# A change to a kernel

A Trainium2 kernel in raw Bass. Each change is traced through the code before it is run; then its result is given, and at the end why.

## The inputs

From the reference program:

~~~python
D_MODEL = 1024
BATCH = 1
SEQ = 512
DEPTH = 1
HEAD_DIM = 64
NSA_HEADS = 8
NSA_KV_HEADS = 2
NSA_REP = NSA_HEADS // NSA_KV_HEADS
CMP_LEN = 32
CMP_STRIDE = 16
CMP_HIDDEN = 256
SLC_LEN = 64
SLC_COUNT = 16
WINDOW = 512
DSA_HEADS = 8
KV_LATENT = 128
IDX_HEADS = 8
IDX_DIM = 64
IDX_TOPK_MAX = 256
N_HEADS_TOTAL = NSA_HEADS + DSA_HEADS
MIX_WIDTH = N_HEADS_TOTAL * HEAD_DIM
N_BUCKETS = 32
BUCKET_EXACT = 16
BUCKET_MAX_DIST = 128
N_EXPERTS = 32
TOP_K = 4
D_EXPERT = D_MODEL
SWIGLU_LIMIT = 7.0
SWIGLU_ALPHA = 1.702
MOE_BLOCK = 128
Q_BLOCK = 128
SLC_Q_BLOCK = 32
FORCE_SCORE = 1e4
LN_EPS = 1e-5
RMS_EPS = 1e-6
DEEPNORM_ALPHA = (2 * DEPTH) ** 0.25
DEEPNORM_BETA = (8 * DEPTH) ** -0.25
IN_COLS = sum(IN_SPLITS)
kernel_name = 'hybrid_nsa_dsa_moe_deepnorm_block'
~~~

The reference program's inputs, by name, type and shape:

~~~text
x: float32 [1, 512, 1024]
c: float32 [1, 1024]
w_ada: float32 [1, 1024, 6144]
b_ada: float32 [1, 6144]
w_in: float32 [1, 1024, 2528]
cmp_k_pos: float32 [1, 32, 64]
cmp_k_w1: float32 [1, 2048, 256]
cmp_k_w2: float32 [1, 256, 64]
cmp_v_pos: float32 [1, 32, 64]
cmp_v_w1: float32 [1, 2048, 256]
cmp_v_w2: float32 [1, 256, 64]
ckv_gain: float32 [1, 128]
kidx_gain: float32 [1, 64]
kidx_bias: float32 [1, 64]
w_uk: float32 [1, 8, 128, 64]
w_uv: float32 [1, 8, 128, 64]
nsa_out_gain: float32 [1, 512]
dsa_out_gain: float32 [1, 512]
rel_bias: float32 [32, 16]
w_out: float32 [1, 1024, 1024]
ln1_gain: float32 [1, 1024]
ln1_bias: float32 [1, 1024]
w_router: float32 [1, 1024, 32]
b_router: float32 [1, 32]
w_gate: float32 [1, 32, 1024, 1024]
b_gate: float32 [1, 32, 1024]
w_up: float32 [1, 32, 1024, 1024]
b_up: float32 [1, 32, 1024]
w_down: float32 [1, 32, 1024, 1024]
b_down: float32 [1, 32, 1024]
ln2_gain: float32 [1, 1024]
ln2_bias: float32 [1, 1024]
~~~

## The kernel

This version passes the check below. Parts that the changes do not touch are left out, as marked.

~~~python
import math
from contextlib import ExitStack
import concourse.bass as bass
import numpy as np
from concourse import mybir
T = 512
D = 1024
P = 128
QT = T // P
KC = D // P
DH = 64
NH = 8
# ... lines 13 to 32 left out
N_VS, N_VW, N_GATE, N_CKV, N_KI, N_WI = 0, 128, 256, 280, 408, 472
SLC, WIN, DSA = 0, 1, 2
STEPS = [(b, p, q) for p in range(4) for q in range(QT) for b in (SLC, WIN)]
STEPS += [(DSA, p, q) for p in range(4, NH) for q in range(QT)]
NS = len(STEPS)
CP = 32
NKK = 56
GT = 32
# ... lines 41 to 43 left out
C_ID, C_TRI, C_IOTA, C_CMASK, C_CAUS, C_TV, C_W = 0, 128, 256, 384, 512, 640, 644
M_J, M_IOTA, M_TIE, M_THR, M_K, M_PAR, M_E, M_W = 0, 1, 33, 66, 82, 210, 338, 339
FIRST_A, FIRST_B = 0, 1
def build_layer(nc, a, out):
    f32, bf16, i32, u32 = mybir.dt.float32, mybir.dt.bfloat16, mybir.dt.int32, mybir.dt.uint32
# ... lines 49 to 51 left out
    with ctx:
        def sb(name, shape, dt=f32):
            return ctx.enter_context(nc.sbuf_tensor(name, shape, dt))
        def sem(name):
            return ctx.enter_context(nc.semaphore(name))
        arena = sb("arena", [P, 48, D])
        ring = arena[:, 0:24, :]
        att = arena[:, 24:40, :].rearrange("p a b -> p (a b)")
        hT = arena[:, 40:44, :].rearrange("p a (c t) -> p (a c) t", t=T)
        pa = arena[:, 44:48, :].rearrange("p a b -> p (a b)")
        ringf = ring[:, :, :].rearrange("p a b -> p (a b)")
# ... lines 63 to 85 left out
        mixT = hT
# ... lines 87 to 99 left out
        sq = part(14208, 4, T)
        sqs = [sq[:, 0, :], sq[:, 2, :]]
        cst = sb("cst", [P, C_W])
        ident = cst[:, C_ID:C_ID + P]
# ... lines 104 to 108 left out
        small = misc[:, 0:600]
# ... lines 110 to 114 left out
        og = small[:, 52:60]
# ... lines 116 to 122 left out
        usum, umin = small[:, 280:376], small[:, 376:472]
        rsum = small[:, 472:568]
        max8 = small[:, 568:576]
        cnt, need = small[:, 576:577], small[:, 577:578]
        kin = work.rearrange("p (q n) -> p q n", q=QT)
        w2 = ringf[:, 20224:20480].rearrange("p (s f d) -> p s f d", s=2, f=2)
        wukv = ringf[:, 20480:21504].rearrange("p (s h d) -> p s h d", s=2, h=NH)
# ... lines 130 to 154 stand in the diff
        cb = cbias[:, :, :].rearrange("p a b -> p (a b)")
# ... lines 156 to 158 left out
        iota4 = moe_cst[:, M_IOTA:M_IOTA + GT].unsqueeze(1).to_broadcast([P, 4, GT])
        TGk = cb[:, 365:377].bitcast(bf16).rearrange("p (q n) -> p q n", q=QT)
        base_i, ends_i, done7_i = cb[:, 377:409].bitcast(i32), cb[:, 445:448].bitcast(i32), cb[:, 413:445].bitcast(i32)
# ... lines 162 to 164 left out
        G2 = cst[:, 256:512]
# ... lines 166 to 196 left out
        def GU(b, k, m):
            return arena[:, 24 * b + 2 * k + m, :]
        def DN(b, q, c):
# ... lines 200 to 205 stand in the diff
        acc_rows = acc_d.rearrange("(t j) n -> t (j n)", j=4)
        bias_d = nc.dram_tensor("expert_bias", (4 * NE, 768), f32).ap()
        bias_rows_d = bias_d.rearrange("(e j) n -> e j n", j=4)
        loads = {}
        def loaded(name):
            if name not in loads:
                loads[name] = sem("ld_" + name)
            return loads[name]
# ... lines 214 to 243 left out
        s_ttr = sem("biased_ready")
        s_exp = sem("exp_ready")
        s_nrm = sem("probs_ready")
        s_T = sem("probs_transposed")
# ... lines 248 to 268 stand in the diff
        s_wd = [sem(f"down{q}_loaded") for q in range(4)]
# ... lines 270 to 274 left out
        s_xe = sem("rows_transposed")
# ... lines 276 to 307 left out
        def _(sp):
# ... lines 309 to 315 stand in the diff
                load(f"ada{n // 2}", ada_half[n], a["w_ada"][0, :, c0:c0 + 512].rearrange("(k p) n -> p k n", p=P))
            load("cst", cst[:, :], a["k_cst"])
            load("tab", onehot, a["k_onehot"])
            load("tab", tab[0:N_BUCKETS, :], a["rel_bias"])
            with nc.allow_non_contiguous_dma(reason="small vectors with features on partitions"):
                load("bada", cT, a["c"].rearrange("b (k p) -> p (b k)", p=P))
# ... lines 322 to 329 left out
            with nc.allow_non_contiguous_dma(reason="small vectors with features on partitions"):
# ... lines 331 to 333 left out
                for half in range(2):
                    hs = slice(half * DH, (half + 1) * DH)
# ... lines 336 to 346 left out
            sp.wait_ge(loaded("tab"), 48)
# ... lines 348 to 352 left out
            def masters_after(p):
                sp.wait_ge(s_ttr, 2 * last_step(p) + 2)
# ... lines 355 to 368 left out
            for m in range(2):
                load("w1", w1[1][:, :, m, :], a["cmp_v_w1"][0].rearrange("(k m p) f -> p m k f", m=2, p=P)[:, m])
            sp.wait_ge(s_proj, NPJ)
# ... lines 372 to 377 stand in the diff
            masters_after(0)
            sp.wait_ge(s_quart, 2)
# ... lines 380 to 382 left out
            sp.wait_ge(s_quart, 3)
# ... lines 384 to 388 left out
            def gate_up_load(k, e, first, m):
                dst = arena[:, row_of(first, 2 * k + m), :]
                if type(first) is not int:
                    dst = dst.rearrange("p a n -> p (a n)")
                src = a["w_up" if m else "w_gate"][0, e].rearrange("a (p k) n -> k p (a n)", k=KC)[k]
                sp.dma_start(dst, src).then_inc(s_wg[k], 16)
            def down_load(q, e, first):
                rows2 = slice(first + 16 + 2 * q, first + 18 + 2 * q) if type(first) is int else ds(first + (16 + 2 * q), 2)
                src = a["w_down"][0, e].rearrange("a (p q c) n -> q p (a c) n", q=4, c=2)[q]
                sp.dma_start(arena[:, rows2, :], src).then_inc(s_wd[q], 16)
            def bias_load(sem_, c0, c1, e, b):
                dst = brow[1:P:GT, b, c0:c1]
                if type(b) is not int:
                    dst = dst.rearrange("p a n -> p (a n)")
                sp.dma_start(dst, bias_rows_d[e, :, c0:c1].rearrange("a j n -> (a j) n")).then_inc(sem_, 16)
            eA, eB = slice(FIRST_A, FIRST_A + 1), slice(FIRST_B, FIRST_B + 1)
            sp.wait_ge(s_quart, 4)
# ... lines 406 to 408 left out
            sp.wait_ge(s_quart, 5)
            for g in range(NG):
# ... lines 411 to 423 stand in the diff
            masters_after(5)
            sp.wait_ge(s_T, NS)
            load("x", x1, a["x"].rearrange("b (q p) n -> p (b q) n", p=P))
            sp.wait_ge(s_PV, NS)
            sp.wait_ge(s_ss, 2)
            sp.wait_ge(loaded("b_exp"), 48)
# ... lines 430 to 436 left out
            def rows_out(q):
                sp.wait_ge(s_h2, q + 1)
                sp.dma_start(h2_rows[q * P:(q + 1) * P, :], h2[:, q % 2, :]).then_inc(s_h2st[q % 2], 16)
# ... lines 440 to 447 left out
            sp.wait_ge(s_mix, 8)
# ... lines 449 to 454 left out
            for k in range(4, KC):
                sp.wait_ge(s_wg[k], 32)
                for m in range(2):
# ... lines 458 to 464 stand in the diff
                sp.wait_ge(s_h2st[n], 32)
# ... lines 466 to 476 left out
            with sp.Fori(2, NE) as x:
# ... lines 478 to 481 left out
                first = b * 24
# ... lines 483 to 496 left out
                for q in range(4):
# ... lines 498 to 500 left out
                        sp.wait_ge(s_dn, done * 3 + q)
# ... lines 502 to 509 stand in the diff
            for q in range(QT):
# ... lines 511 to 514 left out
        def _(pool):
            pool.wait_ge(loaded("cst"), 16)
            nc.gpsimd.memset(cone, 1.0)
            nc.gpsimd.memset(ones, 1.0)
            nc.gpsimd.tensor_copy(identb[:, :], ident).then_inc(s_idb, 1)
            pool.wait_ge(s_X, 16 * 8)
            pool.wait_ge(loaded("small"), 16 * 14)
            nc.gpsimd.memset(blk_pads, 0.0).then_inc(s_blk, 1)
            for s in range(2):
                for g in range(NG):
                    base = X[:, s, g, :]
                    for lh in range(2):
                        v = base[:, 16 * lh:16 * lh + 496].rearrange("p (c l m) -> p l c m", l=8, m=2)[:, :, :, 0]
                        nc.gpsimd.tensor_tensor(
                            blk[s][:, 2 * lh:2 * lh + 2, :, CP * g:CP * g + NCMP], v.rearrange("p (a b) c -> p a b c", b=4),
                            pos2[:, s, 8 * lh:8 * lh + 8].rearrange("p (a b) -> p a b", b=4).unsqueeze(3).to_broadcast([P, 2, 4, NCMP]),
                            ALU.add).then_inc(s_blk, 1)
            own = [0]
            def link(ins):
# ... lines 534 to 544 stand in the diff
                own_sq = sqs[n] if first else sq[:, 2 * n + 1, :]
                if first:
                    nc.gpsimd.tensor_tensor(own_sq, mixT[:, p, :], mixT[:, p, :], ALU.mult).then_inc(s_sq, 1)
                    return
                nc.gpsimd.tensor_tensor(own_sq, mixT[:, p, :], mixT[:, p, :], ALU.mult).then_inc(s_sq, 1)
                if p == NH - 1:
                    return
                pool.wait_ge(s_sq, 7 * n + 2 * (p % 4))
                nc.gpsimd.tensor_tensor(sqs[n], sqs[n], own_sq, ALU.add).then_inc(s_sq, 1)
                pool.wait_ge(s_sq, 7 * n + 2 * (p % 4) + 1)
            pool.wait_ge(s_cTev, 2)
            for p in range(NH - 1):
                squares(p)
# ... lines 558 to 565 stand in the diff
            link(nc.gpsimd.tensor_tensor(sh2r, sh2r, yt[:, 0, :], ALU.add))
            nc.gpsimd.tensor_scalar(ln1g, ln1g, ALPHA, None, ALU.mult)
            nc.gpsimd.tensor_scalar(ln1b, ln1b, ALPHA, None, ALU.mult).then_inc(s_ab, 1)
# ... lines 569 to 577 stand in the diff
                if free is not None:
# ... lines 579 to 613 left out
        def _(pe):
            pe.wait_ge(loaded("tab"), 32)
# ... lines 616 to 623 left out
            pe.wait_ge(loaded("x"), 16)
            pe.wait_ge(loaded("cst"), 16)
# ... lines 626 to 637 left out
            for k in range(KC):
                if k % 2 == 0:
                    pe.wait_ge(loaded(f"ada{k // 2}"), 16)
# ... lines 641 to 643 left out
            last.then_inc(s_quart, 1)
# ... lines 645 to 658 left out
            def after_projection(i):
# ... lines 660 to 707 left out
                if i == 19:
                    pe.wait_ge(s_gTev, 1)
                    pe.wait_ge(s_kvev, 8)
                    pe.wait_ge(loaded("small"), 16 * 14)
# ... lines 712 to 721 left out
            for i, (tr, where, _dst) in enumerate(proj):
                if i in (0, 4, 8, 12, 16):
                    pe.wait_ge(loaded(f"w_in{i // 4}"), 16 * sum(w_in_part(m[1]) == i // 4 for m in W_IN_MOVES))
# ... lines 725 to 744 left out
            def quarters_part(i, m):
                if m == 0:
                    pe.wait_ge(loaded(f"ada{i}"), 48)
                    pe.wait_ge(s_qev, i + 1)
                for k in (2 * m, 2 * m + 1):
                    for j in range(4):
                        last = nc.tensor.matmul(bank[7][32 * j:32 * j + 32, 0:256], siluc[:, k:k + 1].to_broadcast([P, 32]),
                                                ada_half[2 * i + j // 2][:, k, (j % 2) * 256:(j % 2 + 1) * 256],
# ... lines 753 to 780 stand in the diff
                    pe.wait_ge(s_cN, g + 1)
# ... lines 782 to 789 stand in the diff
                        pe.wait_ge(s_cTev, 1)
                    quarters_part(n // 4, n % 4)
            def logits(s):
# ... lines 793 to 797 left out
                for half in range(2):
                    u = 2 * s + half
                    if u >= 3:
                        pe.wait_ge(s_ttr, u - 2)
                    if masked:
                        nc.tensor.matmul(bank[u % 3][:, 0:n], identb[:, :], selm[:, q - 1, 0:n], start=True, stop=False)
                for half in range(2):
                    hs = half_of(half)
# ... lines 806 to 809 left out
                    nc.tensor.matmul(bank[(2 * s + half) % 3][:, 0:n], lhs, rhs, start=not masked, stop=True).then_inc(s_S, 1)
            def transposes(s):
                q = STEPS[s][2]
                pe.wait_ge(s_nrm, 2 * s + 2)
                if s:
                    pe.wait_ge(s_Tev, s)
# ... lines 816 to 819 left out
            def outputs(s):
                b, p, q = STEPS[s]
                pe.wait_ge(s_Tev, s + 1)
# ... lines 823 to 825 left out
                if begins and p >= 2:
                    pe.wait_ge(s_oev, p - 1)
                for kb in range(q + 1):
                    for half in range(2):
                        if b == DSA:
                            v = vd[:, kb, (2 * (p - 4) + half) * DH:(2 * (p - 4) + half + 1) * DH]
                        else:
                            c0 = (N_VS if b == SLC else N_VW) + half * DH
# ... lines 834 to 844 left out
            for s in range(NS + 3):
                if s < NS:
                    logits(s)
                beside(s)
                if 0 <= s - 2 < NS:
# ... lines 850 to 859 stand in the diff
                    pe.wait_ge(s_rTev, 2 * q)
                for k in range(KC):
                    last = nc.tensor.transpose(bank[5 + k // 4][:, (k % 4) * P:(k % 4 + 1) * P], h2[:, q % 2, k * P:(k + 1) * P], ident)
# ... lines 863 to 866 left out
# ... lines 867 to 899 stand in the diff
# ... lines 900 to 932 left out
            def gate_up(b, k, landed):
# ... lines 934 to 938 left out
                last.then_inc(s_a if k == KC - 1 else s_gu, 1)
# ... lines 940 to 956 left out
            pe.wait_ge(loaded("cst"), 48)
# ... lines 958 to 1008 left out
        def _(act):
            act.wait_ge(loaded("bada"), 32)
            nc.scalar.activation(siluc, cT, ACT.Sigmoid).then_inc(s_silu, 1)
            act.wait_ge(s_quart, 1)
            nc.scalar.activation(ada_rows1, bank[7][:, :], ACT.Copy).then_inc(s_qev, 1)
# ... lines 1014 to 1018 left out
            def projected(i):
                act.wait_ge(s_proj, i + 1)
                dst = proj[i][2]
                src = bank[i % 4][:, 0:dst.shape[-1]]
                sc = pj_scale(i)
                nc.scalar.activation(dst, src, ACT.Copy, scale=1.0 if sc is None else sc).then_inc(s_pev[1], 1)
# ... lines 1025 to 1030 left out
            def after_projection(i):
                if i == 3:
# ... lines 1033 to 1036 left out
                    nc.scalar.activation(rs4, rs4, ACT.Sqrt).then_inc(s_sqrt, 1)
                    nc.scalar.activation(rk4, rk4, ACT.Sqrt).then_inc(s_sqrt, 1)
                if i == 7:
                    act.wait_ge(s_ctr, 1)
                    act.wait_ge(loaded("small"), 16 * 14)
                    nc.scalar.activation(ckvT, bank[4][:, :], ACT.Copy, scale=ckvg).then_inc(s_cev, 1)
# ... lines 1043 to 1046 left out
                if i in (13, 17):
                    for j in range(4):
                        act.wait_ge(s_kv, j + 1 if i == 13 else j + 5)
                        nc.scalar.activation((kdT if i == 13 else vd)[:, j, :], bank[4 + j][:, :], ACT.Copy).then_inc(s_kvev, 1)
# ... lines 1051 to 1059 left out
                if i == 18:
                    act.wait_ge(s_gT, 1)
                    nc.scalar.activation(geluT, bank[4][:, 0:256].rearrange("p (f n) -> p f n", f=2), ACT.Copy).then_inc(s_gTev, 1)
                if i == 19:
                    act.wait_ge(s_cmp, 1)
                    nc.scalar.activation(kcmpT[:, :], bank[5][:, 0:CP], ACT.Copy)
                    nc.scalar.activation(vc4, bank[4][:, 0:P].rearrange("p (g d) -> p g d", g=NG), ACT.Copy).then_inc(s_cmpev, 1)
# ... lines 1067 to 1070 left out
            def pair_out(p):
                if p < 4:
                    act.wait_ge(s_O, p + 1)
# ... lines 1074 to 1082 stand in the diff
                    act.wait_ge(s_cSub, g + 1)
                    nc.scalar.activation(Pc[g], Pc[g], ACT.Exp, scale=-1.0).then_inc(s_cExp, 1)
                if s in (7, 9):
# ... lines 1086 to 1093 stand in the diff
            for s in range(NS + 2):
                if s < NS:
                    n = (STEPS[s][2] + 1) * P
                    for u in (2 * s, 2 * s + 1):
                        act.wait_ge(s_ttr, u + 1)
# ... lines 1099 to 1101 left out
                if s >= 2:
                    n = (STEPS[s - 2][2] + 1) * P
                    act.wait_ge(s_T, s - 1)
# ... lines 1105 to 1115 stand in the diff
                    act.wait_ge(s_rl, q)
                for n in range(2):
                    nc.scalar.activation(h2T[:, 4 * n:4 * n + 4, :], bank[5 + n][:, :].rearrange("p (k t) -> p k t", k=4), ACT.Copy).then_inc(s_rTev, 1)
            for q in range(QT):
# ... lines 1120 to 1122 left out
                nc.scalar.activation(lnr[:, 0, q:q + 1], lnr[:, 0, q:q + 1], ACT.Sqrt).then_inc(s_lr, 1)
            h2T_evac(2)
            for q in range(QT):
                if q == QT - 1:
# ... lines 1127 to 1136 stand in the diff
                nc.scalar.activation(sig, gcl, ACT.Sigmoid, scale=1.702).then_inc(s_sig, 1)
# ... lines 1138 to 1147 left out
            def link(ins):
                own[0] += 1
                ins.then_inc(chain_s["act"], 1)
                act.wait_ge(chain_s["act"], own[0])
            def root(q, scale):
                nc.scalar.activation(lnr[:, 0, q:q + 1], lnr[:, 0, q:q + 1], ACT.Sqrt, scale=scale).then_inc(s_lr, 1)
# ... lines 1154 to 1164 left out
        def _(dve):
            own = [0]
            def link(ins):
                own[0] += 1
                ins.then_inc(chain_s["dve"], 1)
                dve.wait_ge(chain_s["dve"], own[0])
            dve.wait_ge(loaded("tab"), 32)
# ... lines 1172 to 1181 left out
            nc.vector.tensor_copy(cbias[:, 41:NKK, :], bank[7][:, 128:136].unsqueeze(1).to_broadcast([P, NKK - 41, NH])).then_inc(s_cbsb, 1)
            dve.wait_ge(s_ada, 1)
            dve.wait_ge(loaded("bada"), 32)
# ... lines 1185 to 1194 left out
            for i in range(0, 8, 2):
                dve.wait_ge(s_proj, i + 1)
                dst = proj[i][2]
                src = bank[i % 4][:, 0:dst.shape[-1]]
                nc.vector.tensor_copy(dst, src).then_inc(s_pev[0], 1)
# ... lines 1200 to 1255 left out
            def topk_round(n):
# ... lines 1257 to 1270 left out
                nc.vector.tensor_scalar(selm[:, q - 1, 0:w], sc, -BIG, BIG, ALU.mult, ALU.add).then_inc(s_sel, 1)
            dve.wait_ge(loaded("tab"), 48)
# ... lines 1273 to 1280 left out
            def biased(s, half):
                b, p, q = STEPS[s]
                n, u = (q + 1) * P, 2 * s + half
                if half == 0:
                    dve.wait_ge(loaded(f"master{p % 2}"), 32 * (p // 2 + 1))
# ... lines 1286 to 1290 left out
                nc.vector.tensor_tensor_reduce(out=Sb[:, s % 4, half, 0:n], in0=bank[u % 3][:, 0:n],
                                               in1=biases, scale=1.0, scalar=3e38,
                                               op0=ALU.add, op1=ALU.min, accum_out=umin[:, u:u + 1]).then_inc(s_ttr, 1)
# ... lines 1294 to 1321 left out
            def cmp_weight(g):
                link(nc.vector.scalar_tensor_tensor(cm[:, 2, :, :], cm[:, 1, :, :], 0.0, cm[:, 1, :, :], ALU.is_equal, ALU.add))
                link(nc.vector.reciprocal(cm[:, 3, :, :], cm[:, 2, :, :]))
                gates = gsig[:, :, 12 * g:12 * g + 12].rearrange("p q (j b) -> p q j b", b=3)[:, :, :, 0]
# ... lines 1326 to 1341 stand in the diff
                if s in (3, 5):
# ... lines 1343 to 1350 stand in the diff
                if s >= 1:
                    dve.wait_ge(s_exp, 2 * s)
                    own[0] += 1
                    nc.vector.reciprocal(rsum[:, 2 * s - 2:2 * s], usum[:, 2 * s - 2:2 * s]).then_inc(chain_s["dve"], 1)
                    r_done = own[0]
                if s < NS:
                    biased(s, 1)
# ... lines 1358 to 1375 stand in the diff
                link(last)
                link(nc.vector.bn_aggr(lnmv[:, q, :], lnst[:, q, :].rearrange("p (a b) -> p a b", a=2)))
                return nc.vector.tensor_scalar(lnr[:, 0, q:q + 1], lnmv[:, q, 1:2], 1e-5, None, ALU.add)
            def choice(q):
# ... lines 1380 to 1386 left out
                nc.vector.tensor_scalar(rsm[:, 2, q:q + 1], rsm[:, 1, q:q + 1], -1.0, float(TOPK_EXP), ALU.mult, ALU.add)
                link(nc.vector.tensor_tensor_scan(cum4[:, q, :], cone[:, 0:NE], eq4[:, q, :], 0.0, ALU.mult, ALU.add))
                link(nc.vector.scalar_tensor_tensor(cum4[:, q, :], cum4[:, q, :], rsm[:, 2, q:q + 1], eq4[:, q, :], ALU.is_le, ALU.mult))
# ... lines 1390 to 1406 stand in the diff
                statistics(t, q).then_inc(s_lv, 1)
                dve.wait_ge(s_lr, q + 1)
# ... lines 1409 to 1414 stand in the diff
                link(nc.vector.tensor_tensor(h2[:, q % 2, :], t, sc2r, ALU.mult))
                nc.vector.tensor_tensor(h2[:, q % 2, :], h2[:, q % 2, :], sh2r, ALU.add).then_inc(s_h2, 1)
                if q == 1:
                    dve.wait_ge(loaded("w_rt"), 32)
                if q >= 2:
                    choice(q - 2)
            def rows_transposed(landed):
                dve.wait_ge(s_g, landed)
                nc.vector.transpose(hTe, xg.rearrange("p (t k) -> p k t", k=KC)).then_inc(s_xe, 1)
# ... lines 1424 to 1432 left out
            def moved_on(summed, before, after, weighted):
                dve.wait_ge(s_idx, summed)
                dve.wait_ge(s_ws, before)
                nc.vector.tensor_copy(held, val[:, 0:3, :]).then_inc(s_val, 1)
                dve.wait_ge(s_val, after)
                dve.wait_ge(s_yb, weighted)
                nc.vector.tensor_copy(val[:, 1:4, :], held).then_inc(s_ws, 1)
            def slot_values(done, after):
                dve.wait_ge(s_rtm, done)
                nc.vector.tensor_reduce(val[:, 0, 1:2], bank[4][:, 3:6], AX.X, ALU.add)
                nc.vector.tensor_reduce(slot_tok, bank[4][:, 0:3], AX.X, ALU.add).then_inc(s_val, 1)
                dve.wait_ge(s_val, after)
                nc.vector.tensor_scalar(idx_g, slot_tok, 4.0, moe_cst[:, M_J:M_J + 1], ALU.mult, ALU.add)
                nc.vector.tensor_scalar(val[:, 0, 0:1], slot_tok, 4.0, moe_cst[:, M_J:M_J + 1], ALU.mult, ALU.add).then_inc(s_idx, 1)
# ... lines 1447 to 1450 left out
            def weighted(b, moved, free):
                dve.wait_ge(s_ws, moved)
                dve.wait_ge(s_sc, free)
                nc.vector.scalar_tensor_tensor(yb, bank[2 * b + 1][:, 0:256], val[:, 3, 1:2], G2, ALU.mult, ALU.mult).then_inc(s_yb, 1)
            def gate_up_bias(b, landed, read):
# ... lines 1456 to 1458 left out
                nc.vector.stream_shuffle(bank[2 * b][:, :], brow[:, b, 0:512], [1] * GT).then_inc(s_gb, 1)
            def down_bias(b, landed, read):
# ... lines 1461 to 1463 left out
                nc.vector.stream_shuffle(bank[2 * b + 1][:, 0:256], brow[:, b, 512:768], [1] * GT).then_inc(s_db, 1)
# ... lines 1465 to 1476 left out
            def weights(first, end):
                dve.wait_ge(s_rex, end)
# ... lines 1479 to 1493 left out
            dve.wait_ge(loaded("cst"), 48)
# ... lines 1495 to 1502 left out
            link(nc.vector.tensor_scalar(cum4, cum4, -1e4, None, ALU.add))
# ... lines 1504 to 1510 stand in the diff
            one_hot(slice(FIRST_B, FIRST_B + 1))
            moved_on(1, 1, 2, 2)
# ... lines 1513 to 1515 left out
            def total_where(mask, dst):
# ... lines 1517 to 1574 left out
            nc.vector.scalar_tensor_tensor(posr[:, :, 0:NE], bank[5][:, 128:160].unsqueeze(1).to_broadcast([P, QT, NE]), 16.0, cum4,
# ... lines 1576 to 1579 left out
            n_items = dve.value_load(ends_i[0:1, 0:1], min_val=NE, max_val=NX)
# ... lines 1581 to 1591 stand in the diff
                dve.wait_ge(s_urd, m + 1)
                dve.wait_ge(s_pr, m + 2)
# ... lines 1594 to 1601 stand in the diff
            gate_up_bias(0, load_of(2), 1)
# ... lines 1603 to 1611 left out
            moved_on(n_items + 2, n_items + 2, n_items * 2 + 4, n_items + 1)
            scatter_indices(n_items + 3, n_items * 16 + 16)
            dve.wait_ge(s_c, n_items + 1)
            weighted(1, n_items + 3, n_items * 16 + 16)
            dve.wait_ge(loaded("rows"), 128)
            for q in range(QT):
                dve.wait_ge(s_al[q], 16)
                t = ft[:, q, :]
                if q == 0:
                    statistics(acc[:, q, :], q).then_inc(s_lv, 1)
                dve.wait_ge(s_lr, QT + q + 1)
                link(nc.vector.reciprocal(lnr[:, 1, q:q + 1], lnr[:, 0, q:q + 1]))
# ... lines 1624 to 1670 left out
~~~

## The check

Each version is built for the chip and then run in the instruction-level simulator with its race detector on. The run must end, and the outputs must be finite and agree with the reference within bounds. A version can fail by a data race, a semaphore race, a deadlock, NaN or inf, wrong values, a read of memory that it has not written, or a refusal by the build. The simulator fills memory that was never written with NaN and refuses most reads of bytes that still belong to an earlier tile.

## Change 1, to the kernel above

~~~diff
--- before.py
+++ after.py
@@ -130,25 +130,26 @@
         sel_s = ringf[:, 21504:23040].rearrange("p (q t) -> p q t", q=3)
         E_sb = ringf[0:16, 21504:21504 + EW]
         selm = ringf[:, 23040:23808].bitcast(bf16).rearrange("p (q t) -> p q t", q=3)
-        rsv = ringf[:, 20480:21504].rearrange("p (n t) -> p n t", n=2)
+        ada_bias = ringf[:, 20480:21504].rearrange("p (u n) -> p u n", u=4)
+        rst, msq, rtmp = small[:, 580:584], small[:, 584:588], small[:, 588:592]
         ones = ringf[:, 24096:24224]
         cone = ringf[:, 24320:24576].bitcast(bf16)
         banks = ctx.enter_context(nc.psum_tensor("banks", [P, 8, 512], f32))
         bank = [banks[:, n, :] for n in range(8)]
+        YB = [(bank[m], bank[n]) for m, n in ((7, 0), (1, 2), (3, 4), (1, 2))]
         XB = [bank[n] for n in (2, 3, 4, 5, 6, 0, 1, 2)]
         e_d = nc.dram_tensor("bias_by_distance", (16, EW), f32).ap()
         w_out = ringf[:, 8192:16384].rearrange("p (k n) -> p k n", k=KC)
         ada_ring = [ringf[:, n * 4096:(n + 1) * 4096].rearrange("p (k n) -> p k n", k=KC) for n in range(4)]
         ada_half = ada_ring + ada_ring
-        rows = [att[:, n * D:(n + 1) * D] for n in (0, 1, 2, 3, 6, 7)]
-        g1r, sc2r, sh2r, ln1g, ln1b, g2r = rows[0:6]
+        rows = [att[:, n * D:(n + 1) * D] for n in (0, 1, 2, 3, 6)]
+        g1r, sc2r, sh2r, ln1g, ln1b = rows[0:5]
         ln2g, ln2b = arena[:, 24, :], arena[:, 25, :]
         x1 = xn
         yt = ringf[:, 16384:18432].rearrange("p (u n) -> p u n", u=2)
         h2 = ringf[:, 18432:20480].rearrange("p (u n) -> p u n", u=2)
         h2T = ringf[:, 20480:21504].rearrange("p (k t) -> p k t", k=KC)
-        pick = ringf[:, 21504:22016].rearrange("p (j m) -> p j m", j=4)
-        ada_part = ringf[:, 22016:23040].rearrange("p (u n) -> p u n", u=4)
+        ada_part = ringf[:, 22016:22784].rearrange("p (u n) -> p u n", u=3)
         w_rt = ringf[:, 23808:24064].rearrange("p (k e) -> p k e", k=KC)
         b_rt = ringf[:, 24064:24096]
         ms = master[:, :, :].rearrange("p a b -> p (a b)")
@@ -200,6 +201,7 @@
             return arena[:, 24 * b + 16 + 2 * q + c, :]
         acc = ringf[:, 0:4096].rearrange("p (q n) -> p q n", q=QT)
         ft = ringf[:, 4096:8192].rearrange("p (q n) -> p q n", q=QT)
+        ada_d = nc.dram_tensor("conditioning", (3, D), f32).ap()
         h2_d = nc.dram_tensor("moe_input", (4 * T, D // 4), f32).ap()
         acc_d = nc.dram_tensor("moe_output", (4 * T, D // 4), f32).ap()
         h2_rows = h2_d.rearrange("(t j) n -> t (j n)", j=4)
@@ -248,21 +250,20 @@
         s_Tev = sem("probsT_in_sbuf")
         s_PV = sem("pv_done")
         s_O, s_oev, s_sq = sem("pair_done"), sem("pair_in_sbuf"), sem("squares_ready")
-        s_ss, s_var, s_rt, s_mix = sem("squares_summed"), sem("mean_squares_ready"), sem("root_ready"), sem("mix_ready")
+        s_ss, s_rt, s_mix = sem("squares_summed"), sem("inverse_roots_ready"), sem("mix_ready")
+        s_rb = sem("inverse_roots_spread")
         s_sel = sem("selection_ready")
         s_gT, s_gTev = sem("gelu_transposed"), sem("geluT_in_sbuf")
         s_cS, s_cSub, s_cExp, s_cN = sem("cmp_logits"), sem("cmp_shifted"), sem("cmp_exp"), sem("cmp_probs")
         s_cT, s_cTev = sem("cmp_T"), sem("cmp_T_in_sbuf")
         s_hTa, s_gsig, s_tab, s_idb = sem("hT_ready_act"), sem("gates_ready"), sem("table_row_ready"), sem("square_bf16_ready")
-        s_row, s_rowev = sem("ada_row_done"), sem("ada_row_in_sbuf")
-        s_quart, s_qev, s_pick = sem("ada_quarters_done"), sem("ada_quarters_in_sbuf"), sem("row_pickers_ready")
+        s_quart, s_qev = sem("ada_quarters_done"), sem("ada_quarters_in_sbuf")
         s_y, s_yrd = sem("w_out_done"), sem("y_used")
         s_lv, s_lr, s_xh, s_h2, s_h2st = sem("ln_var"), sem("ln_root"), sem("xhat_ready"), sem("h2_ready"), [sem(f"h2_stored{n}") for n in range(2)]
         s_ab, s_x1 = sem("ln_rows_ready"), sem("x1_ready")
         s_rT, s_rTev, s_rl, s_rlv, s_rex, s_rnm = sem("h2_transposed"), sem("h2T_in_sbuf"), sem("router_logits"), sem("router_logits_used"), sem("router_exp"), sem("router_max")
         s_selb, s_pos, s_tables = sem("selected_ready"), sem("positions_done"), sem("tables_ready")
         s_zero, s_zst = sem("zero_ready"), sem("moe_output_begun")
-        s_G2 = sem("gate2_in_strips")
         s_gb, s_db = sem("gate_up_bias_in_bank"), sem("down_bias_in_bank")
         s_free, s_open = sem("ring_part_free"), sem("expert_banks_open")
         s_wg = [sem(f"gate_up{k}_loaded") for k in range(KC)]
@@ -309,7 +310,7 @@
             def load(name, dst, src):
                 sp.dma_start(dst, src).then_inc(loaded(name), 16)
             def row_load(n, src):
-                dst = rows[n] if n < 6 else arena[:, 18 + n, :]
+                dst = rows[n] if n < 5 else arena[:, 19 + n, :]
                 load("rows", dst, src.to_broadcast([P, D]))
             def ada_load(n):
                 c0 = (2, 2, 4, 4, 3, 3, 5, 5)[n] * D + (n % 2) * 512
@@ -372,6 +373,10 @@
             sp.wait_ge(s_cmp, 1)
             for n in range(4):
                 ada_load(n)
+            for n, c in enumerate((2, 4, 3, 5)):
+                for j in range(4):
+                    c0 = c * D + 256 * j
+                    load("ada_bias", ada_bias[32 * j:32 * j + 32, n, :], a["b_ada"][:, c0:c0 + 256].to_broadcast([32, 256]))
             sp.wait_ge(s_sel, 3)
             load("w_rt", w_rt, a["w_router"][0].rearrange("(k p) n -> p k n", p=P))
             load("w_rt", b_rt, a["b_router"].to_broadcast([P, NE]))
@@ -411,13 +416,14 @@
                 load("w_out", w_out[half_of(g), 0:4, :], a["w_out"][0, 256 * g:256 * g + 256, :].rearrange("(j d) n -> d j n", d=DH))
             load("w_out", w_out[:, 4:8, :], a["w_out"][0, 512:1024, :].rearrange("(k p) n -> p k n", p=P))
             masters_after(3)
+            sp.wait_ge(s_qev, 4)
+            load("ada_d", ada_d.rearrange("u (j n) -> j u n", j=4), ada_part[0:P:32, :, :])
             sp.wait_ge(s_O, 4)
             for n, name in enumerate(("b_gate", "b_up", "b_down")):
                 load("b_exp", bias_d[:, 256 * n:256 * n + 256], a[name][0].rearrange("e (j n) -> (e j) n", j=4))
-            row_load(0, a["b_ada"][:, 2 * D:3 * D])
-            row_load(1, a["b_ada"][:, 4 * D:5 * D])
-            row_load(2, a["b_ada"][:, 3 * D:4 * D])
-            row_load(5, a["b_ada"][:, 5 * D:6 * D])
+            sp.wait_ge(loaded("ada_d"), 16)
+            for n in range(3):
+                row_load(n, ada_d[n:n + 1, :])
             row_load(3, a["ln1_gain"])
             row_load(4, a["ln1_bias"])
             masters_after(4)
@@ -458,7 +464,6 @@
                     gate_up_load(k, eA, 0, m)
             rows_out(2)
             rows_out(3)
-            sp.wait_ge(s_G2, 4)
             for k in (0, 1, 3):
                 second(k)
             for n in range(2):
@@ -502,8 +507,8 @@
                     sp.wait_ge(s_wd[q], x * 16)
                     down_load(q, e, first)
             sp.wait_ge(s_gu, n_items * 7)
-            row_load(6, a["ln2_gain"])
-            row_load(7, a["ln2_bias"])
+            row_load(5, a["ln2_gain"])
+            row_load(6, a["ln2_bias"])
             sp.wait_ge(s_sc, n_items * 16 + 32)
             for q in range(QT):
                 sp.dma_start(acc[:, q, :], acc_rows[q * P:(q + 1) * P, :]).then_inc(s_al[q], 16)
@@ -534,11 +539,6 @@
                 own[0] += 1
                 ins.then_inc(chain_s["pool"], 1)
                 pool.wait_ge(chain_s["pool"], own[0])
-            pool.wait_ge(s_sel, 3)
-            link(nc.gpsimd.memset(pick, 0.0))
-            for j in range(4):
-                nc.gpsimd.memset(pick[32 * j:32 * j + 1, j, :], 1.0).then_inc(s_pick, 1)
-                pool.wait_ge(s_pick, j + 1)
             def squares(p):
                 pool.wait_ge(s_oev, p + 1)
                 n, first = p // 4, p % 4 == 0
@@ -558,8 +558,7 @@
             pool.wait_ge(s_S, 2 * NS)
             nc.gpsimd.tensor_copy(trib[:, :], cst[:, C_TRI:C_TRI + P]).then_inc(s_idb, 1)
             squares(NH - 1)
-            pool.wait_ge(loaded("rows"), 96)
-            pool.wait_ge(s_rowev, 6)
+            pool.wait_ge(loaded("rows"), 80)
             pool.wait_ge(s_PV, NS)
             link(nc.gpsimd.tensor_tensor(yt[:, 0, :], ln1b, sc2r, ALU.mult))
             nc.gpsimd.tensor_tensor(sc2r, sc2r, ln1g, ALU.mult)
@@ -569,9 +568,11 @@
             for q in range(QT):
                 pool.wait_ge(s_xh, q + 1)
                 pool.wait_ge(s_ab, 1)
+                if q == QT - 1:
+                    pool.wait_ge(s_h2, QT)
                 link(nc.gpsimd.tensor_tensor(x1[:, q, :], yt[:, q % 2, :], ln1g, ALU.mult))
                 nc.gpsimd.tensor_tensor(x1[:, q, :], x1[:, q, :], ln1b, ALU.add).then_inc(s_x1, 1)
-            pool.wait_ge(s_y, QT)
+            pool.wait_ge(s_y, 2 * QT)
             nc.gpsimd.memset(misc[:, 0:512], 0.0).then_inc(s_zero, 1)
             def gather(ready, free):
                 pool.wait_ge(s_idx, ready)
@@ -753,28 +754,33 @@
                                                 start=(k == 0), stop=(k == KC - 1))
                 if m == 3:
                     last.then_inc(s_quart, 1)
-            def spread(n):
-                i, half = n // 2, n % 2
-                if n >= 2:
-                    pe.wait_ge(s_rowev, n - 1)
-                else:
-                    pe.wait_ge(s_pick, 4)
-                    pe.wait_ge(s_var, 2)
-                for j in (2 * half, 2 * half + 1):
-                    last = nc.tensor.matmul(bank[7 - 2 * half][:, (j % 2) * 256:(j % 2 + 1) * 256],
-                                            pick[:, j, :], ada_part[:, i, :], start=True, stop=True)
-                last.then_inc(s_row, 1)
             def sum_of_squares(n):
                 if n == 0:
                     pe.wait_ge(s_sq, 7)
                     pe.wait_ge(s_qev, 5)
-                    nc.tensor.matmul(bank[7][:, :], ones, sqs[0], start=True, stop=True).then_inc(s_ss, 1)
+                    for q in range(QT):
+                        last = nc.tensor.matmul(bank[7][:, q:q + 1], sqs[0][:, q * P:(q + 1) * P], ones[:, 0:1], start=True, stop=True)
+                    last.then_inc(s_ss, 1)
                     return
-                pe.wait_ge(s_ttr, 2 * NS)
-                pe.wait_ge(s_sq, 12)
-                nc.tensor.matmul(bank[0][:, :], ones, sqs[1], start=True, stop=False)
+                pe.wait_ge(s_Tev, NS)
                 pe.wait_ge(s_sq, 13)
-                nc.tensor.matmul(bank[0][:, :], ones, sq[:, 3, :], start=False, stop=True).then_inc(s_ss, 1)
+                for q in range(QT):
+                    nc.tensor.matmul(bank[3][:, q:q + 1], sqs[1][:, q * P:(q + 1) * P], ones[:, 0:1], start=True, stop=False)
+                    last = nc.tensor.matmul(bank[3][:, q:q + 1], sq[:, 3, q * P:(q + 1) * P], ones[:, 0:1], start=False, stop=True)
+                last.then_inc(s_ss, 1)
+            def roots_spread(n):
+                pe.wait_ge(s_rt, n + 1)
+                for q in range(QT):
+                    last = nc.tensor.matmul(bank[4 if n else 7][:, q * P:(q + 1) * P], rst[:, q:q + 1].to_broadcast([P, P]), ident,
+                                            start=True, stop=True)
+                last.then_inc(s_rb, 1)
+            def mixed(q, n, k0, k1):
+                for k in range(k0, k1):
+                    pe.wait_ge(s_mix, k + 1 if k >= 4 else 4)
+                    last = nc.tensor.matmul(YB[q][n][:, :], mixT[:, k, q * P:(q + 1) * P], w_out[:, k, n * 512:(n + 1) * 512],
+                                            start=(k == 0), stop=(k == KC - 1))
+                if k1 == KC:
+                    last.then_inc(s_y, 1)
             def beside(s):
                 if s in (6, 8):
                     g = (s - 6) // 2
@@ -782,8 +788,13 @@
                     for q in range(QT):
                         last = nc.tensor.transpose(bank[7 - g][:, q * P:(q + 1) * P], Pc[g][:, q * P:(q + 1) * P], ident)
                     last.then_inc(s_cT, 1)
+                if s == 38:
+                    sum_of_squares(0)
                 if s == 44:
-                    sum_of_squares(0)
+                    roots_spread(0)
+                if s == 48:
+                    pe.wait_ge(loaded("w_out"), 48)
+                    mixed(0, 0, 0, 3)
                 if 11 <= s < 19 or 22 <= s < 30:
                     n = s - 11 if s < 19 else s - 14
                     if n == 0:
@@ -850,10 +861,19 @@
                     transposes(s - 2)
                 if s >= 3:
                     outputs(s - 3)
+            pe.wait_ge(s_ttr, 2 * NS)
+            mixed(0, 1, 0, 2)
             sum_of_squares(1)
-            pe.wait_ge(loaded("w_out"), 48)
-            pe.wait_ge(s_ttr, 2 * NS)
-            pe.wait_ge(s_Tev, NS)
+            mixed(0, 0, 3, 4)
+            mixed(0, 1, 2, 4)
+            mixed(1, 0, 0, 1)
+            roots_spread(1)
+            mixed(1, 0, 1, 4)
+            for n in range(2):
+                mixed(0, n, 4, KC)
+            mixed(1, 1, 0, 4)
+            for n in range(2):
+                mixed(1, n, 4, KC)
             def router(q):
                 pe.wait_ge(s_h2, q + 1)
                 if q:
@@ -867,33 +887,16 @@
                 for k in range(KC):
                     last = nc.tensor.matmul(bank[7][:, 0:NE], h2T[:, k, :], w_rt[:, k, :], start=(k == 0), stop=(k == KC - 1))
                 last.then_inc(s_rl, 1)
-            def mixed(q, k0, k1):
-                for k in range(k0, k1):
-                    pe.wait_ge(s_mix, k + 1)
-                    for n in range(2):
-                        last = nc.tensor.matmul(bank[1 + 2 * (q % 2) + n][:, :], mixT[:, k, q * P:(q + 1) * P], w_out[:, k, n * 512:(n + 1) * 512],
-                                                start=(k == 0), stop=(k == KC - 1))
-                if k1 == KC:
-                    last.then_inc(s_y, 1)
-            mixed(0, 0, 4)
-            spread(0)
-            spread(1)
-            mixed(1, 0, 4)
-            for n in (2, 3, 4, 5):
-                spread(n)
-            mixed(0, 4, KC)
-            spread(6)
-            spread(7)
-            mixed(1, 4, KC)
             for q in range(2, QT):
-                pe.wait_ge(s_yrd, q - 1)
-                mixed(q, 0, KC)
+                if q == 3:
+                    pe.wait_ge(s_yrd, 2)
+                for n in range(2):
+                    mixed(q, n, 0, KC)
                 if q == 2:
                     pe.wait_ge(loaded("w_rt"), 32)
                     pe.wait_ge(s_oev, NH)
-                    pe.wait_ge(s_rowev, 8)
                     router(0)
-            pe.wait_ge(s_y, QT)
+            pe.wait_ge(s_y, 2 * QT)
             pe.sem_inc(s_free, 1)
             router(1)
             router(2)
@@ -1074,9 +1077,6 @@
                 else:
                     act.wait_ge(s_PV, last_step(p) + 1)
                 nc.scalar.activation(mixT[:, p, :], bank[5 + p % 2][:, :], ACT.Copy).then_inc(s_oev, 1)
-            def quarters_evac(i):
-                act.wait_ge(s_quart, i + 2)
-                nc.scalar.activation(ada_part[:, i, :], bank[7][:, 0:256], ACT.Copy).then_inc(s_qev, 1)
             def beside(s):
                 if s in (2, 4):
                     g = (s - 2) // 2
@@ -1086,8 +1086,6 @@
                     g = (s - 7) // 2
                     act.wait_ge(s_cT, g + 1)
                     nc.scalar.activation(PcT[g], bank[7 - g][:, :], ACT.Copy).then_inc(s_cTev, 1)
-                if s in (15, 19, 26, 30):
-                    quarters_evac({15: 0, 19: 1, 26: 2, 30: 3}[s])
                 for p in range(NH - 1):
                     if s == last_step(p) + 4:
                         pair_out(p)
@@ -1105,11 +1103,7 @@
                     if s >= 5:
                         act.wait_ge(s_PV, s - 4)
                     nc.scalar.activation(PT[:, (s - 2) % 3, :, 0:n], banks[:, 3:5, 0:n], ACT.Copy).then_inc(s_Tev, 1)
-            act.wait_ge(s_var, 1)
-            nc.scalar.activation(rsv[:, 0, :], rsv[:, 0, :], ACT.Sqrt).then_inc(s_rt, 1)
             pair_out(NH - 1)
-            act.wait_ge(s_var, 2)
-            nc.scalar.activation(rsv[:, 1, :], rsv[:, 1, :], ACT.Sqrt).then_inc(s_rt, 1)
             def h2T_evac(q):
                 act.wait_ge(s_rT, q + 1)
                 if q:
@@ -1127,10 +1121,6 @@
                     h2T_evac(3)
                 act.wait_ge(s_rnm, q + 1)
                 nc.scalar.activation(ex4[:, q, :], lg[:, q, :], ACT.Exp, bias=rsm[:, 0, q:q + 1]).then_inc(s_rex, 1)
-            act.wait_ge(s_y, QT)
-            act.wait_ge(s_rowev, 8)
-            for j in range(4):
-                nc.scalar.activation(G2[GT * j:GT * j + GT, :], g2r[GT * j:GT * j + GT, 256 * j:256 * j + 256], ACT.Copy).then_inc(s_G2, 1)
             def sigmoid(read, free):
                 act.wait_ge(s_gdr, read)
                 act.wait_ge(s_pr, free)
@@ -1326,16 +1316,28 @@
                 link(nc.vector.tensor_tensor(cm[:, 3, :, :], cm[:, 3, :, :], gates, ALU.mult))
                 nc.vector.tensor_tensor(quads(Pc[g]), quads(Pc[g]), cm[:, 3, :, :].unsqueeze(3).to_broadcast([P, QT, 4, CP]),
                                         ALU.mult).then_inc(s_cN, 1)
-            def ada_row(n):
-                r = (0, 0, 1, 1, 2, 2, 5, 5)[n]
-                dst = rows[r][:, (n % 2) * 512:(n % 2 + 1) * 512]
-                dve.wait_ge(loaded("rows"), 96)
-                dve.wait_ge(s_row, n + 1)
-                nc.vector.scalar_tensor_tensor(dst, bank[7 - 2 * (n % 2)][:, :], 0.0 if r == 2 else 1.0, dst,
-                                               ALU.add, ALU.add).then_inc(s_rowev, 1)
+            def quarters_used(n):
+                dve.wait_ge(loaded("ada_bias"), 256)
+                dve.wait_ge(s_quart, n + 2)
+                nc.vector.scalar_tensor_tensor(ada_part[:, n, :] if n < 3 else G2, bank[7][:, 0:256], 0.0 if n == 2 else 1.0,
+                                               ada_bias[:, n, :], ALU.add, ALU.add).then_inc(s_qev, 1)
             def mean_squares(n):
                 dve.wait_ge(s_ss, n + 1)
-                nc.vector.tensor_scalar(rsv[:, n, :], bank[0 if n else 7][:, :], 1.0 / 512, 1e-6, ALU.mult, ALU.add).then_inc(s_var, 1)
+                link(nc.vector.tensor_scalar(msq, bank[3 if n else 7][:, 0:QT], 1.0 / 512, 1e-6, ALU.mult, ALU.add))
+                link(nc.vector.tensor_scalar(rst.bitcast(i32), msq.bitcast(i32), -0.5, float(0x5f3759df), ALU.mult, ALU.add))
+            def newton(last):
+                link(nc.vector.tensor_tensor(rtmp, rst, rst, ALU.mult))
+                link(nc.vector.scalar_tensor_tensor(rtmp, rtmp, -0.5, msq, ALU.mult, ALU.mult))
+                ins = nc.vector.scalar_tensor_tensor(rst, rtmp, 1.5, rst, ALU.add, ALU.mult)
+                if last:
+                    ins.then_inc(s_rt, 1)
+                else:
+                    link(ins)
+            def scaled(n, first, end):
+                dve.wait_ge(s_rb, n + 1)
+                for k in range(4 * n + first, 4 * n + end):
+                    nc.vector.scalar_tensor_tensor(mixT[:, k, :], mixT[:, k, :], og[:, k:k + 1], bank[4 if n else 7][:, :],
+                                                   ALU.mult, ALU.mult).then_inc(s_mix, 1)
             def beside(s):
                 if s in (0, 2):
                     cmp_shift(s // 2)
@@ -1343,8 +1345,14 @@
                     cmp_sum((s - 3) // 2)
                 if s in (4, 6):
                     cmp_weight((s - 4) // 2)
-                if s == 46:
+                if s in (15, 19, 26, 30):
+                    quarters_used({15: 0, 19: 1, 26: 2, 30: 3}[s])
+                if s == 39:
                     mean_squares(0)
+                if s in (40, 41, 42):
+                    newton(s == 42)
+                if s in (45, 46):
+                    scaled(0, 2 * s - 90, 2 * s - 88)
             for s in range(NS + 1):
                 if s < NS:
                     biased(s, 0)
@@ -1358,18 +1366,10 @@
                 if s >= 1:
                     weighted_probs(s - 1, r_done)
                 beside(s)
-            for n in range(2):
-                if n:
-                    mean_squares(1)
-                dve.wait_ge(s_rt, n + 1)
-                link(nc.vector.reciprocal(rsv[:, n, :], rsv[:, n, :]))
-                for k in range(4 * n, 4 * n + 4):
-                    dve.wait_ge(s_oev, k + 1)
-                    dve.wait_ge(s_sq, 6 * n + 7)
-                    nc.vector.scalar_tensor_tensor(mixT[:, k, :], mixT[:, k, :], og[:, k:k + 1], rsv[:, n, :],
-                                                   ALU.mult, ALU.mult).then_inc(s_mix, 1)
-            for n in range(8):
-                ada_row(n)
+            mean_squares(1)
+            for n in range(3):
+                newton(n == 2)
+            scaled(1, 0, 4)
             def statistics(src, q):
                 for half in range(2):
                     last = nc.vector.bn_stats(lnst[:, q, half * 6:(half + 1) * 6], src[:, half * 512:(half + 1) * 512])
@@ -1390,17 +1390,16 @@
                 link(nc.vector.tensor_tensor(sel[:, q, :], sel[:, q, :], cum4[:, q, :], ALU.add))
                 nc.vector.tensor_copy(selb[:, q, :], sel[:, q, :]).then_inc(s_selb, 1)
             dve.wait_ge(loaded("x"), 32)
-            dve.wait_ge(s_rowev, 8)
-            dve.wait_ge(s_ab, 1)
+            dve.wait_ge(loaded("rows"), 80)
             for q in range(QT):
-                dve.wait_ge(s_y, q + 1)
                 t = yt[:, q % 2, :]
                 if q >= 2:
                     dve.wait_ge(s_x1, q - 1)
                     dve.wait_ge(s_h2, q - 1)
                 for half in range(2):
                     hs = slice(half * 512, (half + 1) * 512)
-                    last = nc.vector.tensor_tensor(t[:, hs], bank[1 + 2 * (q % 2) + half][:, :], g1r[:, hs], ALU.mult)
+                    dve.wait_ge(s_y, 2 * q + half + 1)
+                    last = nc.vector.tensor_tensor(t[:, hs], YB[q][half][:, :], g1r[:, hs], ALU.mult)
                 last.then_inc(s_yrd, 1)
                 dve.wait_ge(s_yrd, q + 1)
                 link(nc.vector.scalar_tensor_tensor(t, x1[:, q, :], ALPHA, t, ALU.mult, ALU.add))
@@ -1409,6 +1408,8 @@
                 link(nc.vector.reciprocal(lnr[:, 1, q:q + 1], lnr[:, 0, q:q + 1]))
                 nc.vector.tensor_scalar(t, t, lnmv[:, q, 0:1], lnr[:, 1, q:q + 1], ALU.subtract, ALU.mult).then_inc(s_xh, 1)
                 dve.wait_ge(s_xh, q + 1)
+                if q == 0:
+                    dve.wait_ge(s_ab, 1)
                 if q >= 2:
                     dve.wait_ge(s_h2st[q % 2], 16)
                     dve.wait_ge(s_rT, q - 1)
@@ -1504,7 +1505,7 @@
             nc.vector.tensor_copy(posr[:, :, FIRST_A], cum4[:, :, FIRST_A])
             link(nc.vector.tensor_scalar(posr[:, :, FIRST_B], cum4[:, :, FIRST_B], 0.5 * GT, None, ALU.add))
             one_hot(slice(FIRST_A, FIRST_A + 1))
-            dve.wait_ge(s_G2, 4)
+            dve.wait_ge(s_qev, 5)
             dve.wait_ge(s_open, 1)
             gate_up_bias(0, 16, 0)
             slot_values(1, 1)
@@ -1581,11 +1582,13 @@
             n_pairs = dve.value_load(ends_i[0:1, 1:2], min_val=NE // 2, max_val=NX // 2)
             def body(b, m, here, landed, bias_landed):
                 dve.wait_ge(s_a, m + 1)
-                rows_transposed(here)
                 dve.wait_ge(s_pr, m + 1)
                 nc.vector.tensor_scalar(gcl, bank[2 * b][:, 0:256], 7.0, None, ALU.min).then_inc(s_gdr, 1)
                 dve.wait_ge(s_act, m + 1)
                 nc.vector.tensor_scalar(ucl, bank[2 * b][:, 256:512], 7.0, -7.0, ALU.min, ALU.max).then_inc(s_urd, 1)
+                rows_transposed(here)
+                moved_on(m + 2, m + 2, m * 2 + 4, m + 1)
+                slot_values(m + 3, m * 2 + 5)
                 dve.wait_ge(s_gdr, m + 1)
                 dve.wait_ge(s_sig, m + 1)
                 nc.vector.tensor_tensor(gcl, sig, gcl, ALU.mult).then_inc(s_pr, 1)
@@ -1594,8 +1597,6 @@
                 nc.vector.scalar_tensor_tensor(gcl, ucl, 1.0, gcl, ALU.add, ALU.mult).then_inc(s_act, 1)
                 activations_transposed(m + 2, m + 1)
                 down_bias(b, bias_landed, m + 1)
-                moved_on(m + 2, m + 2, m * 2 + 4, m + 1)
-                slot_values(m + 3, m * 2 + 5)
                 one_hot(expert_of(ds(m + 3, 1)))
                 scatter_indices(m + 3, landed)
             body(0, 0, 32, 32, 16)
~~~

### Trace

1. Hunks in order.
 - Views: `rsv`, `pick` and `g2r` go. `ada_bias` (ringf 20480:21504), `rst`/`msq`/`rtmp` (small 580:592) and `YB` come in. `ada_part` shrinks to three units.
 - DRAM `ada_d` is new. Semaphores `s_var`, `s_row`, `s_rowev`, `s_pick`, `s_G2` go; `s_rb` comes in.
 - SP: 16 `ada_bias` loads, one `ada_d` store, three row loads from `ada_d`. `row_load` indices for ln2 become 5 and 6. The `s_G2` wait goes.
 - Pool: the `pick` writes go, the rows wait is 80, `s_h2` is awaited at q=3, `s_y` goes to 8.
 - PE: `spread` goes; column sums, `roots_spread` and a reordered `mixed` come in, with banks 7, 0, 1, 2, 3, 4.
 - ACT: quarter evacuations, square roots and the G2 copies go.
 - DVE: `quarters_used`, `newton`, `scaled`; the `s_ab` wait moves inside the q loop; the body is reordered.

2. `ada_bias` shares 20480:21504 with `wukv`. Can the load overtake projection reads? It follows `sp.wait_ge(s_cmp, 1)`, after the projections. The loads number 4 x 4, so 256 is right. Chunk order (2, 4, 3, 5) matches `ada_load`. The added constant is 0.0 only for n=2 (shift), as before for r == 2. Each destination is [32, 256] at partition 32j, matching `bank[7][32 * j:32 * j + 32, 0:256]`.

3. `s_qev` now has ACT's first increment and four from DVE. Part i of PE waits `s_qev` i+1 before its matmuls, and DVE n waits `s_quart` n+2, so the increments are chained. `sp.wait_ge(s_qev, 4)` covers ada_part 0, 1, 2, and the fifth is G2. The store takes [4, 3, 256] on both sides; `sp.wait_ge(loaded("ada_d"), 16)` stands before the reads of `ada_d`.

4. G2 is cst 256:512 and is now written at s=30, over C_IOTA and C_CMASK. The late readers of those columns are in lines left out, so this place stays undecided.

5. Inverse root: msq = sum/512 + 1e-6, the seed is -0.5*bits + 0x5f3759df, and each round is rst*(1.5 - 0.5*msq*rst*rst). Three rounds converge. Every same-engine dependency is linked; the last round raises `s_rt`. Reusing `rst` for n=1 follows `dve.wait_ge(s_rb, 1)`, so PE's read is over.

6. `s_sq`: group 0 gives 1+2+2+2 = 7, group 1 gives 1+2+2+1, total 13. `sum_of_squares(0)` at s=38 waits 7 and `s_qev` 5. ACT's `pair_out(3)` runs at s=35, so PE is not holding back its own input. `scaled(0)` at s=45 takes k 0,1 and at 46 takes k 2,3. It follows the sums, hence Pool's reads of mixT.

7. Banks. At s=48 bank 7 is overwritten: `mixed` waits `s_mix` 4, past DVE's reads of bank 7. Bank 0 and banks 1, 2 follow `s_ttr` 2*NS. Bank 3 follows `s_Tev` NS. `roots_spread(1)` uses bank 4, evacuated by then. YB[2] is (3, 4); its first writes follow PE's wait for `s_mix` 8, which ends the reads of banks 3 and 4. YB[3] reuses 1, 2 behind `s_yrd` 2. Increments of `s_y` run q0: 1, 2; q1: 3, 4; and so on, matching `2 * q + half + 1`.

8. Moved wait. Pool does `link(nc.gpsimd.tensor_tensor(yt[:, 0, :], ln1b, sc2r, ALU.mult))`, then sc2r, then `link(nc.gpsimd.tensor_tensor(sh2r, sh2r, yt[:, 0, :], ALU.add))`, and raises `s_ab` afterwards. So yt[:, 0, :] is Pool's scratch until `s_ab`. DVE formerly had `dve.wait_ge(s_ab, 1)` before the q loop. It now stands after `s_xh`. At q=0, t is yt[:, 0, :], and DVE writes `t[:, hs]` after only "x" 32, "rows" 80 and `s_y` 1. Does any of these imply that Pool has finished?
 - The "x" and "rows" loads are SP's; no printed wait of theirs follows Pool's scratch work.
 - `s_y` 1 comes from PE after `s_mix` 8, which reaches Pool only through `s_sq` 13. Pool raises that in `squares(NH - 1)`, which precedes the scratch instructions.
 - Nothing else printed on PE's or DVE's path waits for Pool there.
 So DVE's write is unordered with both Pool's write and Pool's read of the same bytes.

9. Is the overlap near in time? The Trainium skill's GPSIMD reference gives about 4.5 us for a two-input 2048-element fp32 op, so about 2.2 us per 1024 elements. Pool's three operations occupy roughly 6.6 us after `squares(7)`. In that time DVE does eleven tiny operations and four 512-wide ones and PE finishes bank 7: about 5 us. The write therefore falls close to Pool's read.

10. Pool's new `s_h2` wait at q=3: DVE's h2 for q=3 needs only `s_x1` 2, so no cycle forms. It does nothing for q=0.

11. "rows" count. After the change, SP issues `row_load` 0, 1, 2, 3, 4: 80. At the tail come 5 and 6: 112. Their destinations `arena[:, 19 + n, :]` are 24 and 25, matching ln2g and ln2b. DVE's tail still reads `dve.wait_ge(loaded("rows"), 128)`, in no hunk. Formerly 6 + 2 loads gave 96, then 128, exactly. Now 112 is the final printed count, so that wait never ends. This is a hang, but at the kernel's tail.

12. Body reorder: `moved_on` and `slot_values` go ahead of the activations. `s_rtm` m+3 depends on the one-hot already made; the places of `weighted` and the PE side are partly left out. No cycle shows in the printed lines.

13. Weighing: two faults stand. The unordered yt[:, 0, :] accesses come at the first layer-norm block. The 112 against 128 hang comes after all experts. The race is met first, with the hang behind it if the race were to go unreported. The forecast is a data race.

Verdict before the run: it fails with a data race (chance of passing: 2 in 100).

### Result

The version failed with a data race.

~~~text
RaceCondition: Single-core race (core 0)
WRITE(arena) without proper synchronization with prior op READ(arena) which is Pool instruction #34, but this WRITE is only synchronized with Pool instructions through #31.
Prior Instruction I-710 :  PL TensorTensor out=[dt.float32@arena_set+26624:[[49152, 128], [1, 1024]]] in=[dt.float32@arena_set+26624:[[49152, 128], [1, 1024]], dt.float32@arena_set+16384:[[49152, 128], [1, 1024]]] op=AluOpType.add  update:S[own_pool]++1
Current Instruction I-4576 : DVE TensorTensor wait:S[w_out_done]>=1 out=[dt.float32@arena_set+16384:[[49152, 128], [1, 512]]] in=[dt.float32@banks_set+3584:[[4096, 128], [1, 512]], dt.float32@arena_set+24576:[[49152, 128], [1, 512]]] op=AluOpType.mult 
~~~

## Trying a fix

Step 8 of the trace found this fault. I-710 is Pool's `sh2r` add, which reads scratch `yt[:, 0, :]` at 16384. I-4576 is DVE's q=0 write there, ordered through Pool #31, not #34. The repair must restore the `s_ab` wait before that write. Step 13's 112 against 128 is mended too.

~~~diff
--- before.py
+++ after.py
@@ -1392,4 +1392,5 @@
             dve.wait_ge(loaded("x"), 32)
             dve.wait_ge(loaded("rows"), 80)
+            dve.wait_ge(s_ab, 1)
             for q in range(QT):
                 t = yt[:, q % 2, :]
@@ -1409,6 +1410,4 @@
                 nc.vector.tensor_scalar(t, t, lnmv[:, q, 0:1], lnr[:, 1, q:q + 1], ALU.subtract, ALU.mult).then_inc(s_xh, 1)
                 dve.wait_ge(s_xh, q + 1)
-                if q == 0:
-                    dve.wait_ge(s_ab, 1)
                 if q >= 2:
                     dve.wait_ge(s_h2st[q % 2], 16)
@@ -1615,5 +1614,5 @@
             dve.wait_ge(s_c, n_items + 1)
             weighted(1, n_items + 3, n_items * 16 + 16)
-            dve.wait_ge(loaded("rows"), 128)
+            dve.wait_ge(loaded("rows"), 112)
             for q in range(QT):
                 dve.wait_ge(s_al[q], 16)
~~~

`s_ab` rises after Pool's linked scratch read, so DVE's first write of `yt[:, 0, :]` becomes ordered. Pool needs nothing from DVE's q loop before raising it, so no cycle forms. Seven row loads give exactly 112 at the tail. The remaining risks are the early write of `G2` over constants and the reordered expert body, whose partners lie partly in left-out lines. A pass is more likely than not. Chance of passing: 76 in 100.

The patched version passed the check.

The run confirms that both repairs together pass, but neither was tested alone, and the patched version was not run on a chip. The fault is cured with more order than needed: DVE's q=0 write also waits for the `ln1g` and `ln1b` scalings, which gives up the moved wait and its overlap. "The repair must restore the `s_ab` wait" is too strong: Pool's scratch could instead move to `yt[:, 1, :]`, untested here.

## Why change 1 failed

The deciding rule, from the Trainium skill's architecture page, is that engines run independently and only semaphores order them. Before the change, `dve.wait_ge(s_ab, 1)` stood ahead of the q loop. Since `s_ab` rises after the scratch work, that one wait protected Pool's write and read alike. A chip is exposed too: a DVE write that lands between Pool's scratch write and its read would put wrong values into `sh2r`, and one that lands before Pool's scratch write would be overwritten. That was not run.

The trace in hindsight. The forecast was right, by the real cause. Step 8 decided it, by following the semaphores back to Pool and finding that the chain ends before the scratch instructions.

Step 11 also holds by the printed counts. The failing run stopped earlier, so the hang itself was not run. The patched version waits for 112 and ends.

Step 4 rested on left-out readers of the constant columns; the passing run raises no objection in the simulator. Step 12 rested partly on left-out lines, and the same pass shows no deadlock there. Step 9's time for PE and DVE is an estimate, and the verdict does not need it.

To carry over. When a wait is moved later past reads or writes on its engine, find every access of another engine to the same bytes that the wait used to order against them. Where at least one of the two is a write, something else must order them. When loads on a shared semaphore are removed, recount every wait on it, including those in code the diff does not touch.
